# A change to a kernel

A Trainium2 kernel in raw Bass. Each change is traced through the code before it is run; then its result is given, and at the end why.

## The inputs

From the reference program:

~~~python
D_MODEL = 1024
BATCH = 1
SEQ = 256
DEPTH = 1
CONV_WIDTH = D_MODEL
CONV_K = 3
RWKV_HEAD = 64
RWKV_HEADS = D_MODEL // RWKV_HEAD
RWKV_WIDTH = RWKV_HEADS * RWKV_HEAD
DECAY_LORA = 64
AAA_LORA = 64
GATE_LORA = 160
N_EXPERTS = 32
TOP_K = 4
D_FF = D_MODEL
SWIGLU_ALPHA = 1.702
SWIGLU_LIMIT = 7.0
MOE_BLOCK = 256
NORM_EPS = 1e-5
GN_EPS = 64e-5
CONV_COLS = 3 * CONV_WIDTH
RWKV_COLS = 3 * RWKV_WIDTH + DECAY_LORA + AAA_LORA + GATE_LORA
GATE_COLS = 2 * D_MODEL
PROJ_COLS = CONV_COLS + RWKV_COLS + GATE_COLS
kernel_name = "hybrid_conv_rwkv7_moe_block"
_drawn_inputs = setup_inputs
def setup_inputs(seed: int = 0) -> dict:
    key = jax.random.key(seed)
    ks = jax.random.split(key, 24)
    L = DEPTH
    nrm = lambda k, shape, scale: jax.random.normal(k, shape, jnp.float32) * scale
    return {
        "x": nrm(ks[0], (BATCH, SEQ, D_MODEL), 1.0),
        "norm_mix_g": 1.0 + nrm(ks[1], (L, D_MODEL), 0.02),
        "w_in": nrm(ks[2], (L, D_MODEL, PROJ_COLS), D_MODEL ** -0.5),
        "conv_w": nrm(ks[3], (L, CONV_K, CONV_WIDTH), CONV_K ** -0.5),
        "shift_mu": jax.random.uniform(ks[4], (L, RWKV_COLS), jnp.float32),
        "decay_w0": jax.random.uniform(ks[5], (L, RWKV_WIDTH), jnp.float32, minval=-6.0, maxval=-1.0),
        "decay_w2": nrm(ks[6], (L, DECAY_LORA, RWKV_WIDTH), 0.1 * DECAY_LORA ** -0.5),
        "iclr_a0": nrm(ks[7], (L, RWKV_WIDTH), 0.5),
        "iclr_a2": nrm(ks[8], (L, AAA_LORA, RWKV_WIDTH), 0.1 * AAA_LORA ** -0.5),
        "gate_g2": nrm(ks[9], (L, GATE_LORA, RWKV_WIDTH), GATE_LORA ** -0.5),
        "k_k": 0.85 + nrm(ks[10], (L, RWKV_WIDTH), 0.02),
        "k_a": 1.0 + nrm(ks[11], (L, RWKV_WIDTH), 0.02),
        "r_k": nrm(ks[12], (L, RWKV_HEADS, RWKV_HEAD), 0.1),
        "ln_x_g": 1.0 + nrm(ks[13], (L, RWKV_WIDTH), 0.02),
        "ln_x_b": nrm(ks[14], (L, RWKV_WIDTH), 0.01),
        "w_out": nrm(ks[15], (L, D_MODEL, D_MODEL), D_MODEL ** -0.5),
        "norm_ffn_g": 1.0 + nrm(ks[16], (L, D_MODEL), 0.02),
        "router_w": nrm(ks[17], (L, D_MODEL, N_EXPERTS), D_MODEL ** -0.5),
        "router_b": nrm(ks[18], (L, N_EXPERTS), 0.01),
        "exp_w1": nrm(ks[19], (L, N_EXPERTS, D_MODEL, 2 * D_FF), D_MODEL ** -0.5),
        "exp_b1": nrm(ks[20], (L, N_EXPERTS, 2 * D_FF), 0.01),
        "exp_w2": nrm(ks[21], (L, N_EXPERTS, D_FF, D_MODEL), D_FF ** -0.5),
        "exp_b2": nrm(ks[22], (L, N_EXPERTS, D_MODEL), 0.01),
        "norm_final_g": 1.0 + nrm(ks[23], (D_MODEL,), 0.02),
    }
def setup_inputs(seed=0):
    import zlib
    import numpy as np
    out = dict(_drawn_inputs(seed))
    spreads = {}
    factors = {'decay_w2': 8.0,
     'k_k': 3.589,
     'k_a': 4.402,
     'ln_x_g': 3.316,
     'ln_x_b': 5.148,
     'exp_b1': 8.0,
     'exp_b2': 8.0,
     'norm_final_g': 2.9}
    for name, (base, spread) in spreads.items():
        noise = np.random.default_rng([zlib.crc32(name.encode()), seed]).standard_normal(out[name].shape)
        drawn = base * np.exp(spread * noise) if base else spread * noise
        out[name] = __import__('jax').numpy.asarray(drawn.astype(out[name].dtype))
    for name, factor in factors.items():
        out[name] = (out[name] * factor).astype(out[name].dtype)
    return out
~~~

## The kernel

This version passes the check below. Parts that the changes do not touch are left out, as marked.

~~~python
from contextlib import ExitStack
import numpy as np
import concourse.bass as bass
from concourse import mybir
ALU = mybir.AluOpType
ACT = mybir.ActivationFunctionType
F32 = mybir.dt.float32
BF16 = mybir.dt.bfloat16
I32 = mybir.dt.int32
U32 = mybir.dt.uint32
AX_X = mybir.AxisListType.X
P = 128
T = 256
D = 1024
TT = T // P
KT = D // P
HEAD = 64
E = 32
TOP = 4
CAP = 64
NORM_EPS, GN_EPS = 1e-5, 64e-5
ALPHA, LIMIT = 1.702, 7.0
KAPPA = float(np.exp(-0.5))
FAR = 1.0e4
COL_GB, COL_GC, COL_XIN = 0, D, 2 * D
COL_R, COL_K, COL_V = 3 * D, 4 * D, 5 * D
COL_LORA = 6 * D
LORA = 288
COL_GATE_CONV = COL_LORA + LORA
# ... lines 30 to 38 stand in the diff
    _n += _w
NCONST = _n
PARAMS = [("norm_mix_g", 8), ("mu_r", 8), ("mu_k", 8), ("mu_v", 8), ("mu_lora", 3), ("w0", 8), ("a0", 8),
          ("k_k", 8), ("k_a", 8), ("r_k", 8), ("ln_g", 8), ("ln_b", 8), ("conv0", 8), ("conv1", 8), ("conv2", 8)]
P_AT, _n = {}, 0
for _name, _w in PARAMS:
    P_AT[_name] = _n
    _n += _w
NPAR = _n
# ... lines 48 to 63 left out
def build(nc, x, w_in, w_out, norm_ffn_g, norm_final_g, w2, a2, g2, router_w, router_b,
          exp_w1, exp_b1, exp_w2, exp_b2, params, consts, out):
    with ExitStack() as ctx:
        def sb(name, shape, dt=F32):
            return ctx.enter_context(nc.sbuf_tensor(name, shape, dt))
        def sem(name):
            return ctx.enter_context(nc.semaphore(name))
        ring = sb("ring", [P, 16, 2048])
# ... lines 72 to 74 left out
        i_XN, i_CS, i_GC, i_GB, i_SW, i_XI, i_G2, i_TMP, i_BON, i_G = range(10)
        flat = lambda i: work[:, i] if i < 7 else ring[:, 5 + i]
        XN, CS, SW, XI, TMP, BON, G = (arr(flat(i)) for i in (i_XN, i_CS, i_SW, i_XI, i_TMP, i_BON, i_G))
        Y = SW
        N_KEPT = NCONST - 144 - 2 * P
        cst = sb("cst", [P, N_KEPT])
        par = sb("par", [P, NPAR])
        inv = sb("inv", [P, 35])
        col = sb("col", [P, 64])
# ... lines 84 to 88 left out
        left0 = sb("left0", [P, D])
        norm_pick, norm_at = left1[:, 0:144], left1[:, 144:144 + 2 * P]
        zb, ub = left0[:, 0:KT * HEAD], left0[:, KT * HEAD:2 * KT * HEAD]
# ... lines 92 to 94 left out
        dec = sb("dec", [P, KT, NCH - 1])
# ... lines 96 to 102 stand in the diff
        temps = (flat(i_GB), spare, ring[:, 4], ring[:, 5])
        mAT, mA, mA2, mL = ([unit(t, i) for t in temps] for i in range(4))
# ... lines 105 to 113 stand in the diff
        y_squared = sem("y_squared")
        y_var = sem("y_var")
        y_root = sem("y_root")
# ... lines 117 to 123 stand in the diff
        h3_left = sem("h3_left")
        group_in = [sem(f"group_in{i}") for i in range(4)]
        w2_half_in = [sem(f"w2_half_in{i}") for i in range(4)]
# ... lines 127 to 133 stand in the diff
        const_rest = sem("const_rest")
# ... lines 135 to 139 left out
        norm_spread = sem("norm_spread")
# ... lines 141 to 146 left out
        dve_chain = sem("dve_chain")
# ... lines 148 to 154 stand in the diff
        blk_shifted = sem("blk_shifted")
# ... lines 156 to 158 left out
        mu_in = sem("mu_in")
# ... lines 160 to 180 left out
        s_made = sem("s_made")
# ... lines 182 to 190 stand in the diff
        b2_split = sem("b2_split")
        b2_used = sem("b2_used")
# ... lines 193 to 211 stand in the diff
        sig_ready = sem("sig_ready")
# ... lines 213 to 215 left out
        y_ready = sem("y_ready")
# ... lines 217 to 228 left out
        LOADS = [0, 1, 2, 0, 1, 2, 0] + [1, 0] * 5 + [2, 1]
        def chunk(n):
            s = 2 * LOADS[n]
# ... lines 232 to 238 stand in the diff
        kinds = [("shifted", b) for b in range(27)]
# ... lines 240 to 267 left out
        GROUP = [8, 12, 4, 0]
# ... lines 269 to 274 left out
        HB = flat(i_XN).rearrange("p (t d) -> p t d", t=TT)
        HN = flat(i_CS).rearrange("p (t d) -> p t d", t=TT)
        XR = HN
        HNT = arr(flat(i_XI))
# ... lines 279 to 283 left out
        b1s = flat(i_G2)[:, 0:1024].bitcast(BF16)
# ... lines 285 to 289 left out
        actb, actT, yb = (flat(i_SW)[:, 512 * i:512 * i + 512] for i in range(3))
# ... lines 291 to 297 left out
        ge = sb("ge", [P, TT, 8])
        gw = sb("gw", [P, TT, E + 1])
        msk = sb("msk", [P, TT, E], BF16)
        aboveb = flat(i_G2)[:, 1536:1600].bitcast(BF16)
        onesb = flat(i_G2)[:, 1600:1664].bitcast(BF16)
        sel1f = flat(i_G2)[:, 1664:1728]
        gcol = sb("gcol", [P, KT])
        rk = sb("rk", [P, TT, E + 1])
        hot = hots[:].rearrange("p (t e k) -> p t e k", t=TT, k=TOP)
        cnt = sb("cnt", [P, 8])
        rounds = sb("rounds", [P, 1], I32)
        sel = sb("sel", [P, TT, CAP], BF16)
        gsel = gsels[:].rearrange("p (t n) -> p t n", t=TT)
        oh = sb("oh", [3 * E, CAP], BF16)
        block = ctx.enter_context(nc.Block())
        @block.sync
# ... lines 314 to 321 stand in the diff
                    sp.wait_ge(dve_e[3], 11)
                elif n >= 3:
                    sp.wait_ge(blk_done, blocks_until(buffer_before(n)))
                s, _ = chunk_in(n)
                if n < NIN:
                    at = 0
                    for c0, width in stream[n]:
# ... lines 329 to 334 stand in the diff
                                 w_out[0].rearrange("(k p) n -> p k n", p=P)[:, :, c0:c0 + CHUNK]).then_inc(s, 16)
                if n == 1:
                    sp.dma_start(flat(i_GB)[0:64, 0:D], w2[0]).then_inc(lora_in, 16)
                    sp.dma_start(flat(i_GB)[64:128, 0:D], a2[0]).then_inc(lora_in, 16)
                    sp.dma_start(flat(i_GB)[:, D:2 * D], g2[0, 0:P]).then_inc(lora_in, 16)
# ... lines 340 to 350 left out
            def load_w1(e, u, j, half=None):
                src = exp_w1[0, bass.ds(e, 1), j * 4 * P:(j + 1) * 4 * P, :]
                g = group(u, j)
                if half is None:
                    dst = ring[:, GROUP[g]:GROUP[g] + 4, :].rearrange("p s n -> p (s n)")
# ... lines 356 to 361 left out
            def load_w2(e, u, j):
                g = group(u, 2)
                src = exp_w2[0, bass.ds(e, 1), j * 4 * P:(j + 1) * 4 * P, :].rearrange(
                    "a (p s) n -> p (a s n)", s=4)
                dst = ring[:, GROUP[g] + 2 * j:GROUP[g] + 2 * j + 2, :].rearrange("p s n -> p (s n)")
# ... lines 367 to 404 left out
            for t in range(TT):
                sp.wait_ge(out_ready, t + 1)
                sp.dma_start(out[0, t * P:(t + 1) * P, :], HB[:, t, :]).then_inc(out_done, 16)
            sp.wait_ge(out_done, 16 * TT)
# ... lines 409 to 427 stand in the diff
                    kind, m = kinds[b - 2]
# ... lines 429 to 436 left out
            def project(b):
                n, c0, width = blocks[b]
                bank_free(b)
# ... lines 440 to 445 stand in the diff
                last.then_inc(blk_done, 1)
# ... lines 447 to 754 left out
            OUT = ((4, 5), (0, 1))
            def out_product(t, half, k0, n=4):
                s, v = chunk_in(NIN + half)
                pe.wait_ge(s, v)
                for k in range(k0, k0 + n):
                    if t + half == 0:
                        pe.wait_ge(conv_added, k + 1)
# ... lines 762 to 781 stand in the diff
                return last
# ... lines 783 to 802 stand in the diff
            pe.wait_ge(sel_ready, 1)
            for k in range(KT):
# ... lines 805 to 816 stand in the diff
                        for s in range(3):
                            last = mm(ps[6][:, k * CAP:(k + 1) * CAP], H3[:, t, s, every_fourth(k)],
                                      sel[:, t, :], start=t + s == 0, stop=t + s == 3)
# ... lines 820 to 852 stand in the diff
# ... lines 853 to 855 left out
                    for part in range(2):
# ... lines 857 to 868 left out
                    last = nc.tensor.transpose(ps[4][:, c * P:(c + 1) * P], actb[:, every_fourth(c)], C("ident"))
# ... lines 870 to 872 left out
                    last = nc.tensor.transpose(ps[7][:, t * P:(t + 1) * P], gsel[:, t, :], C("ident"))
# ... lines 874 to 880 left out
                for j in range(4):
# ... lines 882 to 885 left out
                    for i in range(2):
                        k = 2 * j + i
                        lhs = actT[:, (k % 4) * P + (k // 4) * CAP:(k % 4) * P + (k // 4) * CAP + CAP]
                        for half in range(2):
                            last = mm(ps[7][64 * half:64 * half + 64, :], lhs,
# ... lines 891 to 896 stand in the diff
                with pe.Fori(0, E // 4) as i:
                    for u in range(4):
                        expert(r, i, u)
            pe.wait_ge(y_ready, n_rounds * E + 1)
            for t in range(TT):
                for half in range(2):
                    last = mm(ps[2 * t + half][:, :], gts[64 * half:64 * half + 64, t * P:(t + 1) * P],
                              yb[64 * half:64 * half + 64, :], start=False, stop=False, skip_group_check=True)
                last.then_inc(last_sum, 1)
# ... lines 906 to 911 stand in the diff
                act.wait_ge(x_in[t], 16)
                af(flat(i_SW)[:, 0:D], flat(i_G2)[:, t * D:(t + 1) * D], ACT.Square,
                   accum_out=col[:, t:t + 1]).then_inc(act_rms, 1)
# ... lines 915 to 928 stand in the diff
                if bias is None:
                    af(o, src, ACT.Copy).then_inc(lora_copied, 1)
                else:
                    af(o, src, ACT.Sigmoid, bias=bias).then_inc(lora_copied, 1)
# ... lines 933 to 938 left out
            act.dma_start(gcol[:], norm_ffn_g[0].rearrange("(k p) -> p k", p=P),
                          allow_slow_non_contiguous=True).then_inc(late_in, 16)
# ... lines 941 to 1007 left out
            def turned(c, i, dst):
                act.wait_ge(pe_f[c], 4 + i)
                af(dst[:, :, toks(c)], by_m(ps[BANK_B[c]][:, :]), ACT.Copy).then_inc(act_f[c], 1)
# ... lines 1011 to 1106 left out
            act.dma_start(gffn, norm_ffn_g[0:1, :].partition_broadcast(P)).then_inc(gffn_in, 16)
# ... lines 1108 to 1112 left out
            take_gc(6)
# ... lines 1114 to 1149 stand in the diff
            part(2, 1)
            act.wait_ge(h3_cast, 6)
            act.dma_start(gfin, norm_final_g.partition_broadcast(P)).then_inc(gfin_in, 16)
            act.wait_ge(rounds_in, 1)
            n_rounds = act.value_load(rounds[0:1, 0:1], min_val=1, max_val=4)
            with act.Fori(0, n_rounds) as r:
                with act.Fori(0, E) as e:
                    it = r * E + e
                    act.wait_ge(glu_ready, it + 1)
                    af(sig, glu, ACT.Sigmoid, scale=ALPHA).then_inc(sig_ready, 1)
                    act.wait_ge(gathered, it + 2)
                    af(xe, ps[6][:, :], ACT.Copy).then_inc(xe_ready, 1)
# ... lines 1162 to 1169 stand in the diff
            ptt, pcp = nc.gpsimd.tensor_tensor, nc.gpsimd.tensor_copy
            by_m = lambda t: t.rearrange("p (m n) -> p m n", m=KT)
            def first_e(c):
                pool.wait_ge(dve_e[c], 1)
# ... lines 1174 to 1180 stand in the diff
            pool.wait_ge(b1_split, 1)
            ptt(b1f[0:nb, :], b1f[0:nb, :], b1s[0:nb, :], ALU.subtract).then_inc(b1_split, 1)
# ... lines 1183 to 1185 left out
            pcp(b1s[E:2 * E, :], b1m[E:2 * E, :]).then_inc(b1_split, 1)
# ... lines 1187 to 1222 left out
            def left(t, s_):
                pool.wait_ge(h3_cast, 3 * t + s_ + 1)
                ptt(h3tmp[t], HN[:, t, :] if s_ == 0 else h3tmp[t], H3[:, t, s_, :], ALU.subtract).then_inc(h3_left, 1)
            left(0, 0)
            left(0, 1)
            pool.wait_ge(wout_done, 2 * TT)
            nc.gpsimd.memset(yb, 0.0).then_inc(y_ready, 1)
            nc.gpsimd.memset(gts, 0.0).then_inc(gt_ready, 1)
# ... lines 1231 to 1239 stand in the diff
            linked = [0]
            def link(ins):
                linked[0] += 1
                ins.then_inc(dve_chain, 1)
                v.wait_ge(dve_chain, linked[0])
            def per_feature(name, n=T):
                return par[:, P_AT[name]:P_AT[name] + KT].unsqueeze(2).to_broadcast([P, KT, n])
            def root_mean(src, dst, signal):
                ts(col[:, dst:dst + 2], col[:, src:src + 2], 1.0 / D, NORM_EPS, ALU.mult, ALU.add).then_inc(signal, 1)
            nc.vector.memset(col[:, 30:31], NORM_EPS)
            link(nc.vector.memset(col[:, 31:32], GN_EPS))
            v.wait_ge(act_rms, 2)
# ... lines 1252 to 1263 stand in the diff
            for i, n in enumerate(("mu_k", "mu_r", "mu_v", "k_a")):
                link(ts(inv[:, 3 + 8 * i:11 + 8 * i], par[:, P_AT[n]:P_AT[n] + 8], -1.0, 1.0, ALU.mult, ALU.add))
            v.sem_inc(dve_rms, 1)
# ... lines 1267 to 1296 left out
            v.sem_inc(dve_step, 1)
            shift(12)
            v.wait_ge(norm_root, 1)
            nc.vector.reciprocal(nrm, nrm).then_inc(norm_inv, 1)
            shift(13)
            v.wait_ge(factor_made, KT)
# ... lines 1303 to 1309 stand in the diff
                    last = tt(KK[:, m, :], KK[:, m, :], ps[4 + g][:, T * i:T * i + T], ALU.mult)
            link(last)
            v.sem_inc(dve_step, 1)
# ... lines 1313 to 1549 left out
            gate_in(7)
# ... lines 1551 to 1564 stand in the diff
            v.wait_ge(gffn_in, 16)
            v.wait_ge(b2_split, 6)
# ... lines 1567 to 1600 stand in the diff
            def pick_gates(e):
                for t in range(TT):
                    ts(gsel[:, t, :], C("slot"), rk[:, t, bass.ds(e, 1)], gw[:, t, bass.ds(e, 1)],
                       ALU.is_equal, ALU.mult).then_inc(gsel_ready, 1)
# ... lines 1605 to 1612 stand in the diff
                link(stt(cnt[:, 5:6], cnt[:, 4:5], float(n * CAP), cnt[:, 5:6], ALU.is_gt, ALU.add))
# ... lines 1614 to 1620 stand in the diff
            for t in range(TT):
# ... lines 1622 to 1629 stand in the diff
                    it = r * E + e
                    v.wait_ge(gathered, it + 1)
                    pick_rows(e + 1)
                    v.wait_ge(w_used, it * 12 + 24)
                    ts(glu, ps[4][:, :], LIMIT, None, ALU.min).then_inc(glu_ready, 1)
                    ts(lin, ps[5][:, :], LIMIT, -LIMIT, ALU.min, ALU.max).then_inc(u_free, 1)
# ... lines 1636 to 1645 left out
                    v.wait_ge(b2_used, it + 1)
                    pick_bias(e + 1)
                    v.wait_ge(w_used, it * 12 + 28)
                    cp(yb, ps[7][:, :]).then_inc(y_ready, 1)
                v.wait_ge(sel_ready, (r + 1) * E + 1)
                v.wait_ge(gsel_ready, (r + 1) * (2 * E) + 2)
# ... lines 1652 to 1671 stand in the diff
# ... lines 1672 to 1679 left out
    parts = [one("norm_mix_g"), mu[0:D], mu[D:2 * D], mu[2 * D:3 * D], lora, one("decay_w0"), one("iclr_a0"),
# ... lines 1681 to 1689 left out
~~~

## The check

Each version is built for the chip and then run in the instruction-level simulator with its race detector on. The run must end, and the outputs must be finite and agree with the reference within bounds. A version can fail by a data race, a semaphore race, a deadlock, NaN or inf, wrong values, a read of memory that it has not written, or a refusal by the build. The simulator fills memory that was never written with NaN and refuses most reads of bytes that still belong to an earlier tile.

## Change 1, to the kernel above

~~~diff
--- before.py
+++ after.py
@@ -30,9 +30,10 @@
 COL_GATE_RWKV = COL_GATE_CONV + D
 CHUNK = 512
 NCH = T // HEAD
-CONSTS = [("ident", P), ("above", P), ("head_ones", P), ("ones", P), ("slot", P), ("expert", E), ("pick", E),
+CONSTS = [("ident", P), ("above", P), ("head_ones", P), ("ones", P), ("slot", P), ("expert", E),
           ("ident64", 64), ("above64", 64), ("above_eq64", 64), ("centre64", 64), ("below8", 64), ("above8", 64),
-          ("pair8", 64), ("pair16", 64), ("pair32", 64), ("norm_pick", 144), ("norm_spread", 2 * P)]
+          ("pair8", 64), ("pair16", 64), ("pair32", 64), ("pick", E + 8),
+          ("norm_pick", 144), ("norm_spread", 2 * P)]
 C_AT, _n = {}, 0
 for _name, _w in CONSTS:
     C_AT[_name] = _n
@@ -96,7 +97,9 @@
         gn = sb("gn", [P, 2, 4, KT])
         C = lambda n, w=P: cst[:, C_AT[n]:C_AT[n] + w]
         pc = lambda n, m, h=P: par[0:h, P_AT[n] + m:P_AT[n] + m + 1]
-        ps = [ctx.enter_context(nc.psum_tensor(f"ps{i}", [P, 512], F32)) for i in range(8)]
+        sums = [ctx.enter_context(nc.psum_tensor(f"sums{t}", [P, D], F32)) for t in range(TT)]
+        ps = [sums[i // 2][:, 512 * (i % 2):512 * (i % 2) + 512] for i in range(4)]
+        ps += [ctx.enter_context(nc.psum_tensor(f"ps{i}", [P, 512], F32)) for i in range(4, 8)]
         UNIT = KT * HEAD
         unit = lambda t, i: t[:, i * UNIT:(i + 1) * UNIT]
         mE, mAK, mRK, mRB = ([unit(t, c) for c in range(NCH)] for t in (ring[:, 11], flat(i_CS), flat(i_TMP), flat(i_GC)))
@@ -105,9 +108,10 @@
         mS, mP, mPT = mAT, mA, mA2
         yt = [unit(flat(i_GB), i) for i in range(2)]
         sq = left1[:, 0:UNIT]
+        ones_row, scale_diag = left0[:, 0:P], left0[:, P:P + T]
         gffn, gfin = flat(i_GB)[:, 1024:2048], flat(i_CS)[:, 0:1024]
         HG = (flat(i_CS)[:, 1024:2048], flat(i_GB)[:, 0:1024])
-        const_in = sem("const_in")
+        par_in = sem("par_in")
         x_in = [sem(f"x_in{t}") for t in range(TT)]
         b1_in = sem("b1_in")
         factors_ready = sem("factors_ready")
@@ -117,7 +121,7 @@
         y_normed = sem("y_normed")
         y_turned = sem("y_turned")
         lora_in = sem("lora_in")
-        slot_in = [sem(f"slot_in{i}") for i in range(12)]
+        slot_in = [sem(f"slot_in{i}") for i in range(3)]
         xres_in = sem("xres_in")
         late_in = sem("late_in")
         h3_cast = sem("h3_cast")
@@ -127,7 +131,6 @@
         gfin_in = sem("gfin_in")
         half_in = {(1, 0): sem("second_half_in"), (1, 1): sem("refill_half_in"), (3, 1): sem("last_half_in")}
         last_sum = sem("last_sum")
-        scaled_on_pool = sem("scaled_on_pool")
         merged = sem("merged")
         y_gated = sem("y_gated")
         hs_copied = sem("hs_copied")
@@ -148,7 +151,9 @@
         act_chain = sem("act_chain")
         act_rms = sem("act_rms")
         dve_rms = sem("dve_rms")
-        xt_ready = sem("xt_ready")
+        ident_in = sem("ident_in")
+        xt_weighted = sem("xt_weighted")
+        ones_made = sem("ones_made")
         xn_ready = sem("xn_ready")
         blk_done = sem("blk_done")
         blk_scaled = sem("blk_scaled")
@@ -182,9 +187,18 @@
         s_taken = sem("s_taken")
         wout_done = sem("wout_done")
         xt_done = sem("xt_done")
-        dve_h = sem("dve_h")
-        act_h = sem("act_h")
-        pe_h = sem("pe_h")
+        rows_added = sem("rows_added")
+        rows_turned = sem("rows_turned")
+        rows_rooted = sem("rows_rooted")
+        half_squares = sem("half_squares")
+        bias_made = sem("bias_made")
+        hn_made = sem("hn_made")
+        hn_weighted = sem("hn_weighted")
+        inv_made = sem("inv_made")
+        routed = sem("routed")
+        ranked = sem("ranked")
+        gaps_made = sem("gaps_made")
+        gates_made = sem("gates_made")
         rounds_in = sem("rounds_in")
         b2_in = sem("b2_in")
         b1_split = sem("b1_split")
@@ -193,19 +207,21 @@
         oh_ready = sem("oh_ready")
         gsel_ready = sem("gsel_ready")
         outs_zeroed = sem("outs_zeroed")
+        outs_seeded = sem("outs_seeded")
+        half_scaled = sem("half_scaled")
+        rows_summed = sem("rows_summed")
         sel1f_ready = sem("sel1f_ready")
         rw_ready = sem("rw_ready")
         gffn_in = sem("gffn_in")
         bf_consts = sem("bf_consts")
-        hnt_half = sem("hnt_half")
+        hnt_dve = sem("hnt_dve")
+        hnt_act = sem("hnt_act")
         sel_ready = sem("sel_ready")
         gathered = sem("gathered")
         gate_turned = sem("gate_turned")
         xe_ready = sem("xe_ready")
-        mask0 = sem("mask0")
-        rank0 = sem("rank0")
+        mask_made = sem("mask_made")
         gt_ready = sem("gt_ready")
-        b1_used = sem("b1_used")
         w_used = sem("w_used")
         u_free = sem("u_free")
         glu_ready = sem("glu_ready")
@@ -232,7 +248,7 @@
             return ring[:, s:s + 2, :].rearrange("p s c -> p (s c)").rearrange("p (k c) -> p k c", k=KT)
         def chunk_in(n):
             parts = [len(stream[i]) if i < NIN else 1 for i in range(n + 1) if LOADS[i] == LOADS[n]]
-            return slot_in[2 * LOADS[n]], 16 * sum(parts)
+            return slot_in[LOADS[n]], 16 * sum(parts)
         def buffer_before(n):
             return max(i for i in range(n) if LOADS[i] == LOADS[n])
         blocks = [(0, 0, P), (0, P, P), (0, 2 * P, 32)]
@@ -314,8 +330,6 @@
         def _(sp):
             for t in range(TT):
                 sp.dma_start(flat(i_G2)[:, t * D:(t + 1) * D], x[0, t * P:(t + 1) * P, :]).then_inc(x_in[t], 16)
-            sp.dma_start(cst[:, 0:P], consts[:, 0:P]).then_inc(const_in, 16)
-            sp.dma_start(par[:], params).then_inc(const_in, 16)
             for n in range(NIN + 2):
                 if n == NIN:
                     sp.wait_ge(dve_e[2], 11)
@@ -329,6 +343,11 @@
                         sp.dma_start(chunk(n)[:, :, at:at + width],
                                      w_in[0].rearrange("(k p) n -> p k n", p=P)[:, :, c0:c0 + width]).then_inc(s, 16)
                         at += width
+                    if n == 0:
+                        mu_tail = P_AT["mu_lora"] + 2
+                        for g in range(4):
+                            sp.dma_start(col[32 * g:32 * g + 32, 40:41], params[0:32, mu_tail:mu_tail + 1],
+                                         allow_slow_non_contiguous=True).then_inc(mu_in, 16)
                 else:
                     c0 = (n - NIN) * CHUNK
                     sp.dma_start(chunk(n)[:, :, :],
@@ -409,19 +428,24 @@
         @block.tensor
         def _(pe):
             mm = nc.tensor.matmul
-            pe.wait_ge(const_in, 32)
-            pe.wait_ge(xt_ready, 2)
-            xs = ring[:, 11]
-            for k in range(KT):
-                if k >= 4:
-                    pe.wait_ge(xn_ready, k - 3)
-                for t in range(TT):
-                    last = nc.tensor.transpose(ps[k % 4][:, t * P:(t + 1) * P],
-                                               xs[:, t * D + k * P:t * D + (k + 1) * P], C("ident"))
-                last.then_inc(xt_done, 1)
+            def turned(j):
+                return ps[j][:, 0:T] if j < 7 else ps[6][:, T:2 * T]
+            pe.wait_ge(ident_in, 16)
+            for t in range(TT):
+                pe.wait_ge(x_in[t], 16)
+                for k in range(KT):
+                    last = nc.tensor.transpose(turned(k)[:, t * P:(t + 1) * P],
+                                               flat(i_G2)[:, t * D + k * P:t * D + (k + 1) * P], C("ident"))
+                    if t == 1:
+                        last.then_inc(xt_done, 1)
+            pe.wait_ge(ones_made, 1)
+            for t in range(TT):
+                pe.wait_ge(dve_rms, t + 2)
+                last = mm(ps[7][:, t * P:(t + 1) * P], ones_row, scale_diag[:, t * P:(t + 1) * P], start=True, stop=True)
+            last.then_inc(norm_spread, 1)
             def bank_free(b):
                 if b < 4:
-                    pe.wait_ge(xn_ready, KT)
+                    pe.wait_ge(xt_weighted, b + 1)
                 elif b < N_FIRST:
                     pe.wait_ge(blk_shifted, b - 3)
                 else:
@@ -440,6 +464,8 @@
                 s, v = chunk_in(n)
                 pe.wait_ge(s, v)
                 for k in range(KT):
+                    if b == 0:
+                        pe.wait_ge(xn_ready, k + 1)
                     for g in range(4 if width == 32 else 1):
                         last = mm(bank_of(b)[width * g:width * g + width, 0:T], chunk(n)[:, k, c0:c0 + width], XN[:, k, :],
                                   start=k == 0, stop=k == KT - 1)
@@ -762,20 +788,19 @@
                     last = mm(ps[OUT[t][half]][:, :], Y[:, k, t * P:(t + 1) * P], chunk(NIN + half)[:, k, :],
                               start=k == 0, stop=k == KT - 1)
                 return last
-            def turn_hb(t):
-                pe.wait_ge(dve_h, (1, 3)[t])
+            def turn_hb(t, half):
+                pe.wait_ge(rows_added, 2 * t + half + 1)
                 if t == 0:
                     pe.wait_ge(y_gated, NCH)
-                for k in range(KT):
-                    last = nc.tensor.transpose(ps[(2, 6)[t] + k // 4][:, (k % 4) * P:(k % 4) * P + P],
+                for k in range(4 * half, 4 * half + 4):
+                    last = nc.tensor.transpose(ps[(2, 6)[t] + half][:, (k % 4) * P:(k % 4) * P + P],
                                                HB[:, t, k * P:(k + 1) * P], C("ident"))
-                    if k % 4 == 3:
-                        last.then_inc(pe_h, 1)
+                last.then_inc(rows_turned, 1)
             def route(t, half):
-                if half == 0:
-                    pe.wait_ge(hnt_half, t + 1)
+                if t == half:
+                    pe.wait_ge(hnt_dve, t + 1)
                 else:
-                    pe.wait_ge(act_h, 2 + 2 * t)
+                    pe.wait_ge(hnt_act, t + 1)
                 for k in range(4 * half, 4 * half + 4):
                     last = mm(ps[4 + t][:, 0:E], HNT[:, k, t * P:(t + 1) * P], rw[:, k, :],
                               start=k == 0, stop=k == KT - 1)
@@ -783,20 +808,23 @@
             out_product(0, 0, 0, 8).then_inc(wout_done, 1)
             out_product(0, 1, 0, 8).then_inc(wout_done, 1)
             out_product(1, 0, 0, 8).then_inc(wout_done, 1)
-            turn_hb(0)
-            out_product(1, 1, 0, 4)
+            turn_hb(0, 0)
+            turn_hb(0, 1)
+            out_product(1, 1, 0, 2)
             pe.wait_ge(rw_ready, 1)
             route(0, 0)
-            route(0, 1).then_inc(pe_h, 1)
-            out_product(1, 1, 4, 4).then_inc(wout_done, 1)
+            route(0, 1).then_inc(routed, 1)
+            out_product(1, 1, 2, 5)
             pe.wait_ge(bf_consts, 2)
-            pe.wait_ge(mask0, 1)
-            mm(ps[4][:, E:2 * E], aboveb, msk[:, 0, :], start=True, stop=True).then_inc(rank0, 1)
+            pe.wait_ge(mask_made, 1)
+            mm(ps[4][:, E:2 * E], aboveb, msk[:, 0, :], start=True, stop=True).then_inc(ranked, 1)
+            out_product(1, 1, 7, 1).then_inc(wout_done, 1)
             pe.wait_ge(wout_done, 2 * TT)
             pe.sem_inc(w_used, 8)
-            turn_hb(1)
+            turn_hb(1, 0)
+            turn_hb(1, 1)
             route(1, 0)
-            route(1, 1).then_inc(pe_h, 1)
+            route(1, 1).then_inc(routed, 1)
             def every_fourth(k):
                 return slice(4 * P * (k // 4) + k % 4, 4 * P * (k // 4 + 1), 4)
             pe.wait_ge(h3_cast, 3)
@@ -805,12 +833,26 @@
                 for s in range(3):
                     mm(ps[6][:, k * CAP:(k + 1) * CAP], H3[:, 0, s, every_fourth(k)], sel[:, 0, :],
                        start=k + s == 0, stop=False, skip_group_check=True)
-            pe.wait_ge(act_h, 4)
-            pe.wait_ge(dve_h, 5)
+            def first_bias(count):
+                pe.wait_ge(oh_ready, count)
+                for part in range(2):
+                    for half in range(2):
+                        mm(ps[4 + part][64 * half:64 * half + 64, :], oh[:, :],
+                           b1s[0:3 * E, part * D + half * 512:part * D + half * 512 + 512],
+                           start=True, stop=False)
+            pe.wait_ge(u_free, 1)
+            first_bias(1)
+            pe.wait_ge(mask_made, 2)
             mm(ps[7][:, E:2 * E], onesb, msk[:, 0, :], start=True, stop=False)
             mm(ps[7][:, E:2 * E], aboveb, msk[:, 1, :], start=False, stop=True)
             mm(ps[7][:, 2 * E:3 * E], onesb, msk[:, 0, :], start=True, stop=False)
-            mm(ps[7][:, 2 * E:3 * E], onesb, msk[:, 1, :], start=False, stop=True).then_inc(pe_h, 1)
+            mm(ps[7][:, 2 * E:3 * E], onesb, msk[:, 1, :], start=False, stop=True).then_inc(ranked, 1)
+            pe.wait_ge(y_ready, 1)
+            pe.wait_ge(gt_ready, 1)
+            zeros = yb.bitcast(BF16)
+            for i in range(4):
+                last = mm(ps[i][:, :], zeros[:, 0:P], zeros[:, 0:512], start=True, stop=True)
+            last.then_inc(outs_zeroed, 1)
             def gather():
                 for k in range(KT):
                     for t in range(TT):
@@ -820,33 +862,21 @@
                 last.then_inc(gathered, 1)
             def combine(count):
                 pe.wait_ge(y_ready, count)
+                pe.wait_ge(outs_seeded, 2 * TT)
                 for t in range(TT):
                     for half in range(2):
                         last = mm(ps[2 * t + half][:, :], gts[64 * half:64 * half + 64, t * P:(t + 1) * P],
                                   yb[64 * half:64 * half + 64, :], start=False, stop=False, skip_group_check=True)
                 last.then_inc(combined, 1)
             pe.wait_ge(sel1f_ready, 1)
+            pe.wait_ge(hn_made, 2)
             for k in range(KT):
                 last = mm(ps[6][:, k * CAP:(k + 1) * CAP], HN[:, 1, every_fourth(k)], sel1f, start=False, stop=k == KT - 1,
                           skip_group_check=True)
             last.then_inc(gathered, 1)
-            pe.wait_ge(y_ready, 1)
-            pe.wait_ge(gt_ready, 1)
-            zeros = yb.bitcast(BF16)
-            for i in range(4):
-                last = mm(ps[i][:, :], zeros[:, 0:P], zeros[:, 0:512], start=True, stop=True)
-            last.then_inc(outs_zeroed, 1)
             def expert(r, i, u):
                 it = r * E + i * 4 + u
                 turn_no = r * (E // 4) + i
-                pe.wait_ge(u_free, it + 1)
-                pe.wait_ge(oh_ready, it + 1)
-                for part in range(2):
-                    for half in range(2):
-                        last = mm(ps[4 + part][64 * half:64 * half + 64, :], oh[:, :],
-                                  b1s[0:3 * E, part * D + half * 512:part * D + half * 512 + 512],
-                                  start=True, stop=False)
-                last.then_inc(b1_used, 1)
                 pe.wait_ge(xe_ready, it + 1)
                 for k in range(8):
                     if k % 4 == 2 and (u, k // 4) in half_in:
@@ -891,6 +921,8 @@
                                       ring[:, slot(u, 8 + j), i * D + half * 512:i * D + half * 512 + 512],
                                       start=False, stop=k == 7)
                     last.then_inc(w_used, 1)
+                pe.wait_ge(u_free, it + 2)
+                first_bias(it + 2)
             pe.wait_ge(rounds_in, 1)
             n_rounds = pe.value_load(rounds[0:1, 0:1], min_val=1, max_val=4)
             with pe.Fori(0, n_rounds) as r:
@@ -906,6 +938,8 @@
         @block.scalar
         def _(act):
             af = nc.scalar.activation
+            act.dma_start(cst[:, 0:P], consts[:, 0:P]).then_inc(ident_in, 16)
+            act.dma_start(par[:], params).then_inc(par_in, 16)
             act.wait_ge(dve_chain, 1)
             af(gn[:, 0, 0, 0:1], col[:, 31:32], ACT.Sqrt)
             for t in range(TT):
@@ -915,14 +949,12 @@
                 act.wait_ge(act_rms, t + 1)
             act.wait_ge(dve_rms, 1)
             af(col[:, 4:6], col[:, 2:4], ACT.Sqrt).then_inc(act_rms, 1)
-            mu_tail = P_AT["mu_lora"] + 2
-            for g in range(4):
-                act.dma_start(col[32 * g:32 * g + 32, 40:41], params[0:32, mu_tail:mu_tail + 1],
-                              allow_slow_non_contiguous=True).then_inc(mu_in, 16)
+            act.wait_ge(par_in, 16)
             for k in range(KT):
                 act.wait_ge(xt_done, k + 1)
-                af(XN[:, k, :], ps[k % 4][:, 0:T], ACT.Copy, scale=pc("norm_mix_g", k)).then_inc(xn_ready, 1)
-            act.wait_ge(dve_rms, 3)
+                src = ps[k][:, 0:T] if k < 7 else ps[6][:, T:2 * T]
+                af(XN[:, k, :], src, ACT.Copy, scale=pc("norm_mix_g", k)).then_inc(xt_weighted, 1)
+            act.wait_ge(dve_rms, 4)
             def take_lora(i, dst, bias=None):
                 act.wait_ge(lora_done, i + 1)
                 o, src = dst[:, i // 2 % KT if i < 2 * KT else i % KT, :], ps[4 + i % 4][:, 0:T]
@@ -1114,36 +1146,42 @@
             take_gc(7)
             gate_conv(6)
             gate_conv(7)
-            def root_of_squares(t, src, dst, squared, ready, n, signal):
-                act.wait_ge(ready, n)
-                af(squared[:, t, :], HB[:, t, :], ACT.Square, accum_out=col[:, src + t:src + t + 1]).then_inc(act_chain, 1)
-                squares[0] += 1
-                act.wait_ge(act_chain, squares[0])
-                af(col[:, dst + t:dst + t + 1], col[:, src + t:src + t + 1], ACT.Sqrt, scale=1.0 / D,
-                   bias=col[:, 30:31]).then_inc(signal, 1)
-            squares = [0]
             GC_rows = flat(i_GC).rearrange("p (t d) -> p t d", t=TT)
             def part(s_, t):
                 if s_ == 0:
-                    act.wait_ge(dve_h, 2 + 2 * t)
+                    act.wait_ge(hn_made, t + 1)
                 else:
                     act.wait_ge(h3_left, 2 * t + s_)
                 af(H3[:, t, s_, :], HN[:, t, :] if s_ == 0 else h3tmp[t], ACT.Copy).then_inc(h3_cast, 1)
-            def take_hb(t):
-                act.wait_ge(pe_h, 3 * t + 2)
-                af(HNT[:, 4:8, t * P:(t + 1) * P],
-                   ps[(2, 6)[t] + 1][:, :].rearrange("p (k n) -> p k n", k=4), ACT.Copy).then_inc(act_h, 1)
+            def take_hb(t, half):
+                act.wait_ge(rows_turned, 2 * t + half + 1)
+                af(HNT[:, 4 * half:4 * half + 4, t * P:(t + 1) * P],
+                   ps[(2, 6)[t] + half][:, :].rearrange("p (k n) -> p k n", k=4), ACT.Copy).then_inc(hnt_act, 1)
+            def square_half(half):
+                act.wait_ge(rows_added, 3 + half)
+                af(flat(i_GC)[:, 1536:2048], HB[:, 1, 512 * half:512 * half + 512], ACT.Square,
+                   accum_out=col[:, 32 + half:33 + half]).then_inc(half_squares, 1)
             act.wait_ge(b2_split, 6)
-            root_of_squares(0, 8, 12, HN, dve_h, 1, act_h)
-            take_hb(0)
+            act.wait_ge(rows_added, 2)
+            af(HN[:, 0, :], HB[:, 0, :], ACT.Square, accum_out=col[:, 8:9]).then_inc(act_chain, 1)
+            act.wait_ge(act_chain, 1)
+            af(col[:, 12:13], col[:, 8:9], ACT.Sqrt, scale=1.0 / D, bias=col[:, 30:31]).then_inc(rows_rooted, 1)
+            take_hb(0, 1)
             part(0, 0)
+            square_half(0)
             part(1, 0)
-            root_of_squares(1, 8, 12, HN, dve_h, 3, act_h)
-            take_hb(1)
             part(2, 0)
+            take_hb(1, 0)
+            square_half(1)
+            act.wait_ge(half_squares, 2)
+            act.wait_ge(bias_made, 1)
+            af(col[:, 13:14], col[:, 33:34], ACT.Sqrt, scale=1.0 / D, bias=col[:, 34:35]).then_inc(rows_rooted, 1)
+            act.wait_ge(hn_weighted, 2)
+            act.wait_ge(inv_made, 1)
+            af(HN[:, 1, :], HN[:, 1, :], ACT.Copy, scale=col[:, 15:16]).then_inc(hn_made, 1)
             part(0, 1)
-            act.wait_ge(dve_h, 6)
-            af(ge[:, :, 0:TOP], ge[:, :, 0:TOP], ACT.Exp).then_inc(act_h, 1)
+            act.wait_ge(gaps_made, 1)
+            af(ge[:, :, 0:TOP], ge[:, :, 0:TOP], ACT.Exp).then_inc(gates_made, 1)
             act.wait_ge(gathered, 1)
             af(xe, ps[6][:, :], ACT.Copy).then_inc(xe_ready, 1)
             part(1, 1)
@@ -1162,8 +1200,21 @@
                     act.wait_ge(act_turned, it + 1)
                     af(actT, ps[4][:, :], ACT.Copy).then_inc(at_ready, 1)
             af(gn[:, 0, 0, 0:1], col[:, 31:32], ACT.Sqrt)
-            for t in range(TT):
-                root_of_squares(t, 16, 20, GC_rows, dve_h, 8 + t, act_h)
+            def square_half(t, half):
+                act.wait_ge(last_sum, t + 1)
+                if not half:
+                    act.wait_ge(half_scaled, 2 * t + 1)
+                af(GC_rows[:, t, 512 * half:512 * half + 512], ps[2 * t + half], ACT.Square,
+                   accum_out=col[:, 32 + 2 * t + half:33 + 2 * t + half]).then_inc(half_squares, 1)
+            def root_rows(t):
+                act.wait_ge(rows_summed, t + 1)
+                af(col[:, 20 + t:21 + t], col[:, 36 + t:37 + t], ACT.Sqrt, scale=1.0 / D, bias=col[:, 30:31]).then_inc(rows_rooted, 1)
+            square_half(0, 1)
+            square_half(0, 0)
+            square_half(1, 1)
+            root_rows(0)
+            square_half(1, 0)
+            root_rows(1)
         @block.gpsimd
         def _(pool):
             nb = 3 * E
@@ -1174,7 +1225,9 @@
                 ptt(by_m(mE[c]), by_m(mAT[c]), C("ident64", 64).unsqueeze(1).to_broadcast([P, KT, HEAD]),
                     ALU.add).then_inc(e1_made[c], 1)
             per_feature = lambda name: par[:, P_AT[name]:P_AT[name] + KT].unsqueeze(2).to_broadcast([P, KT, T])
-            pool.wait_ge(xt_ready, 2)
+            nc.gpsimd.memset(ones_row, 1.0).then_inc(ones_made, 1)
+            pool.wait_ge(xt_done, KT)
+            pool.wait_ge(act_rms, 2)
             pool.wait_ge(const_rest, 32)
             pool.wait_ge(b1_in, 48)
             pcp(b1s[0:nb, :], b1f[0:nb, :]).then_inc(b1_split, 1)
@@ -1231,9 +1284,6 @@
             pool.wait_ge(sel1f_ready, 1)
             left(1, 0)
             left(1, 1)
-            pool.wait_ge(dve_h, 9)
-            pool.wait_ge(gfin_in, 16)
-            ptt(HG[1], HB[:, 1, :], gfin, ALU.mult).then_inc(scaled_on_pool, 1)
         @block.vector
         def _(v):
             tt, ts, stt, cp = nc.vector.tensor_tensor, nc.vector.tensor_scalar, nc.vector.scalar_tensor_tensor, nc.vector.tensor_copy
@@ -1252,12 +1302,14 @@
             root_mean(0, 2, dve_rms)
             v.wait_ge(act_rms, 3)
             link(nc.vector.reciprocal(col[:, 6:8], col[:, 4:6]))
+            v.wait_ge(ident_in, 16)
             for t in range(TT):
-                last = ts(ring[:, 11, t * D:(t + 1) * D], flat(i_G2)[:, t * D:(t + 1) * D], col[:, 6 + t:7 + t], None, ALU.mult)
-                last.then_inc(xt_ready, 1)
-            v.wait_ge(xt_ready, 2)
-            v.sem_inc(dve_rms, 1)
-            v.wait_ge(const_in, 32)
+                ts(scale_diag[:, t * P:(t + 1) * P], C("ident"), col[:, 6 + t:7 + t], None, ALU.mult).then_inc(dve_rms, 1)
+            v.wait_ge(norm_spread, 1)
+            for k in range(KT):
+                v.wait_ge(xt_weighted, k + 1)
+                tt(XN[:, k, :], XN[:, k, :], ps[7][:, 0:T], ALU.mult).then_inc(xn_ready, 1)
+            v.wait_ge(par_in, 16)
             link(ts(inv[:, 0:2], par[:, P_AT["mu_lora"]:P_AT["mu_lora"] + 2], -1.0, 1.0, ALU.mult, ALU.add))
             v.wait_ge(mu_in, 64)
             link(ts(inv[:, 2:3], col[:, 40:41], -1.0, 1.0, ALU.mult, ALU.add))
@@ -1303,7 +1355,7 @@
             v.wait_ge(key_made, KT)
             link(tt(Kt, Kt, G, ALU.mult))
             shift(14)
-            v.wait_ge(norm_spread, 1)
+            v.wait_ge(norm_spread, 2)
             for i in range(2):
                 for g in range(4):
                     m = 4 * i + g
@@ -1551,14 +1603,16 @@
             gate_conv(7)
             add_conv(7)
             def choose(t):
-                v.wait_ge(pe_h, 3 * t + 3)
+                v.wait_ge(routed, t + 1)
                 link(stt(lg[:, t, :], ps[4 + t][:, 0:E], col[:, 14 + t:15 + t], rb, ALU.mult, ALU.add))
+                if t:
+                    v.sem_inc(u_free, 1)
                 link(nc.vector.max(mx[:, t, :], lg[:, t, :]))
                 link(nc.vector.max_index(mi[:, t, :], mx[:, t, :], lg[:, t, :]))
                 link(cp(mif[:, t, :], mi[:, t, :]))
                 link(tt(hot[:, t], C("expert", E).unsqueeze(2).to_broadcast([P, E, TOP]),
                         mif[:, t, 0:TOP].unsqueeze(1).to_broadcast([P, E, TOP]), ALU.is_equal))
-                link(nc.vector.tensor_reduce(msk[:, t, :], hot[:, t], AX_X, ALU.max))
+                nc.vector.tensor_reduce(msk[:, t, :], hot[:, t], AX_X, ALU.max).then_inc(mask_made, 1)
             OUT = ((4, 5), (0, 1))
             v.wait_ge(xres_in, 16 * TT)
             v.wait_ge(late_in, 16 * 3)
@@ -1567,34 +1621,45 @@
             def add_rows(t, half):
                 s_ = slice(512 * half, 512 * half + 512)
                 v.wait_ge(wout_done, 2 * t + half + 1)
-                return tt(HB[:, t, s_], XR[:, t, s_], ps[OUT[t][half]][:, :], ALU.add)
-            def norm_rows(t):
-                v.wait_ge(pe_h, 3 * t + 1)
-                cp(HNT[:, 0:4, t * P:(t + 1) * P],
-                   ps[(2, 6)[t]][:, :].rearrange("p (k n) -> p k n", k=4)).then_inc(hnt_half, 1)
-                v.wait_ge(act_h, 1 + 2 * t)
-                link(nc.vector.reciprocal(col[:, 14 + t:15 + t], col[:, 12 + t:13 + t]))
-                stt(HN[:, t, :], HB[:, t, :], col[:, 14 + t:15 + t], gffn, ALU.mult, ALU.mult).then_inc(dve_h, 1)
+                tt(HB[:, t, s_], XR[:, t, s_], ps[OUT[t][half]][:, :], ALU.add).then_inc(rows_added, 1)
+            def take_hb(t, half):
+                v.wait_ge(rows_turned, 2 * t + half + 1)
+                cp(HNT[:, 4 * half:4 * half + 4, t * P:(t + 1) * P],
+                   ps[(2, 6)[t] + half][:, :].rearrange("p (k n) -> p k n", k=4)).then_inc(hnt_dve, 1)
+            def weigh(half):
+                s_ = slice(512 * half, 512 * half + 512)
+                v.wait_ge(rows_added, 3 + half)
+                tt(HN[:, 1, s_], HB[:, 1, s_], gffn[:, s_], ALU.mult).then_inc(hn_weighted, 1)
+            def rank(t, bank):
+                v.wait_ge(mask_made, t + 1)
+                link(ts(rk[:, t, 0:E], msk[:, t, :], -FAR, FAR, ALU.mult, ALU.add))
+                v.wait_ge(ranked, t + 1)
+                link(tt(rk[:, t, 0:E], rk[:, t, 0:E], ps[bank][:, E:2 * E], ALU.add))
             add_rows(0, 0)
-            add_rows(0, 1).then_inc(dve_h, 1)
-            norm_rows(0)
+            add_rows(0, 1)
+            take_hb(0, 0)
+            v.wait_ge(rows_rooted, 1)
+            link(nc.vector.reciprocal(col[:, 14:15], col[:, 12:13]))
+            stt(HN[:, 0, :], HB[:, 0, :], col[:, 14:15], gffn, ALU.mult, ALU.mult).then_inc(hn_made, 1)
             add_rows(1, 0)
+            weigh(0)
+            v.wait_ge(half_squares, 1)
+            ts(col[:, 34:35], col[:, 32:33], 1.0 / D, NORM_EPS, ALU.mult, ALU.add).then_inc(bias_made, 1)
             choose(0)
-            v.sem_inc(mask0, 1)
-            add_rows(1, 1).then_inc(dve_h, 1)
-            link(ts(rk[:, 0, 0:E], msk[:, 0, :], -FAR, FAR, ALU.mult, ALU.add))
-            v.wait_ge(rank0, 1)
-            link(tt(rk[:, 0, 0:E], rk[:, 0, 0:E], ps[4][:, E:2 * E], ALU.add))
+            rank(0, 4)
             ts(sel[:, 0, :], C("slot", CAP), rk[:, 0, 0:1], None, ALU.is_equal).then_inc(sel_ready, 1)
-            norm_rows(1)
+            ts(oh[:], C("ones", CAP)[0:3 * E], cst[0:3 * E, C_AT["pick"]:C_AT["pick"] + 1], None, ALU.mult).then_inc(oh_ready, 1)
+            add_rows(1, 1)
+            take_hb(1, 1)
+            weigh(1)
+            v.wait_ge(rows_rooted, 2)
+            nc.vector.reciprocal(col[:, 15:16], col[:, 13:14]).then_inc(inv_made, 1)
+            v.wait_ge(inv_made, 1)
             choose(1)
-            v.sem_inc(dve_h, 1)
-            v.sem_inc(u_free, 1)
+            rank(1, 7)
+            ts(sel1f, C("slot", CAP), rk[:, 1, 0:1], None, ALU.is_equal).then_inc(sel1f_ready, 1)
             link(tt(ge[:, :, 0:TOP], mx[:, :, 0:TOP], mx[:, :, 0:1].to_broadcast([P, TT, TOP]), ALU.subtract))
-            v.sem_inc(dve_h, 1)
-            link(ts(rk[:, 1, 0:E], msk[:, 1, :], -FAR, FAR, ALU.mult, ALU.add))
-            v.wait_ge(pe_h, 7)
-            link(tt(rk[:, 1, 0:E], rk[:, 1, 0:E], ps[7][:, E:2 * E], ALU.add))
+            v.sem_inc(gaps_made, 1)
             def pick_rows(e):
                 tt(sel[:], C("slot", CAP).unsqueeze(1).to_broadcast([P, TT, CAP]),
                    rk[:, :, bass.ds(e, 1)].to_broadcast([P, TT, CAP]), ALU.is_equal).then_inc(sel_ready, 1)
@@ -1605,8 +1670,6 @@
             def pick_bias(e):
                 ts(oh[:], C("ones", CAP)[0:3 * E], cst[0:3 * E, bass.ds(e + C_AT["pick"], 1)], None,
                    ALU.mult).then_inc(oh_ready, 1)
-            ts(sel1f, C("slot", CAP), rk[:, 1, 0:1], None, ALU.is_equal).then_inc(sel1f_ready, 1)
-            pick_bias(0)
             link(nc.vector.tensor_reduce(cnt[:, 4:5], ps[7][:, 2 * E:3 * E], AX_X, ALU.max))
             link(ts(cnt[:, 5:6], cnt[:, 4:5], float(CAP), 1.0, ALU.is_gt, ALU.add))
             for n in range(2, T // CAP):
@@ -1614,7 +1677,7 @@
             link(cp(rounds[:], cnt[:, 5:6]))
             v.sem_inc(rounds_in, 1)
             link(ts(rk[:, :, E:E + 1], rk[:, :, 0:1], -float(CAP), None, ALU.add))
-            v.wait_ge(act_h, 5)
+            v.wait_ge(gates_made, 1)
             link(nc.vector.tensor_reduce(cnt[:, 0:TT], ge[:, :, 0:TOP], AX_X, ALU.add))
             link(nc.vector.reciprocal(cnt[:, 2:2 + TT], cnt[:, 0:TT]))
             link(tt(ge[:, :, 0:TOP], ge[:, :, 0:TOP], cnt[:, 2:2 + TT].unsqueeze(2).to_broadcast([P, TT, TOP]), ALU.mult))
@@ -1622,8 +1685,11 @@
                 link(tt(hot[:, t], hot[:, t], ge[:, t, 0:TOP].unsqueeze(1).to_broadcast([P, E, TOP]), ALU.mult))
             link(nc.vector.tensor_reduce(gw[:, :, 0:E], hot, AX_X, ALU.add))
             link(cp(gw[:, :, E:E + 1], gw[:, :, 0:1]))
-            v.sem_inc(dve_h, 1)
             pick_gates(0)
+            v.wait_ge(outs_zeroed, 1)
+            for t in range(TT):
+                for half in range(2):
+                    cp(ps[2 * t + half], HB[:, t, 512 * half:512 * half + 512]).then_inc(outs_seeded, 1)
             n_rounds = v.value_load(rounds[0:1, 0:1], min_val=1, max_val=4)
             with v.Fori(0, n_rounds) as r:
                 with v.Fori(0, E) as e:
@@ -1652,20 +1718,28 @@
                 ts(rk[:], rk[:], -float(CAP), None, ALU.add).then_inc(round_ready, 1)
                 v.wait_ge(round_ready, r + 1)
             v.wait_ge(gfin_in, 16)
-            for t in range(TT):
+            def scale_half(t, half):
+                s_ = slice(512 * half, 512 * half + 512)
                 v.wait_ge(last_sum, t + 1)
-                for half in range(2):
-                    s_ = slice(512 * half, 512 * half + 512)
-                    last = tt(HB[:, t, s_], HB[:, t, s_], ps[2 * t + half][:, :], ALU.add)
-                last.then_inc(dve_h, 1)
-            v.wait_ge(dve_h, 8)
-            link(tt(HG[0], HB[:, 0, :], gfin, ALU.mult))
-            for t in range(TT):
-                v.wait_ge(act_h, 6 + t)
+                if half:
+                    v.wait_ge(half_squares, 2 * t + 3)
+                tt(HG[t][:, s_], ps[2 * t + half], gfin[:, s_], ALU.mult).then_inc(half_scaled, 1)
+            def scale_rows(t):
+                v.wait_ge(rows_rooted, TT + t + 1)
                 link(nc.vector.reciprocal(col[:, 22 + t:23 + t], col[:, 20 + t:21 + t]))
-                if t:
-                    v.wait_ge(scaled_on_pool, 1)
+                v.wait_ge(half_scaled, 2 * t + 2)
                 ts(HB[:, t, :], HG[t], col[:, 22 + t:23 + t], None, ALU.mult).then_inc(out_ready, 1)
+            def sum_row(t):
+                v.wait_ge(half_squares, 2 * t + 4)
+                tt(col[:, 36 + t:37 + t], col[:, 32 + 2 * t:33 + 2 * t], col[:, 33 + 2 * t:34 + 2 * t], ALU.add).then_inc(rows_summed, 1)
+            scale_half(0, 0)
+            scale_half(0, 1)
+            sum_row(0)
+            scale_half(1, 0)
+            scale_rows(0)
+            scale_half(1, 1)
+            sum_row(1)
+            scale_rows(1)
 _DIRECT = ["x", "w_in", "w_out", "norm_ffn_g", "norm_final_g", "decay_w2", "iclr_a2", "gate_g2", "router_w",
            "router_b", "exp_w1", "exp_b1", "exp_w2", "exp_b2"]
 def kernel(**inputs):
~~~

### Trace

1. Inventory, in diff order.
 - `CONSTS`: "pick" moves and becomes `E + 8` wide.
 - PSUM: `sums[t]` are [P, 1024]; `ps[0..3]` are views of them.
 - `ones_row` and `scale_diag` lie in `left0`.
 - Semaphores: several renamed or split, `slot_in` 12 to 3.
 - SP: constant loads go to ACT, the four `mu_in` loads come to SP.
 - PE head: raw x transposed into banks 0-6, a spread product into bank 7.
 - PE route: `turn_hb` by half, `first_bias` hoisted, zeroing moved earlier, `outs_seeded`.
 - ACT: weighting of XN, half squares, HN row 1, final half squares.
 - Pool: `ones_made`, new waits before `b1s`, `HG[1]` product removed.
 - DVE: spread multiply, `rank`, `weigh`, seeding, new tail.

2. Constants. `N_KEPT = NCONST - 144 - 2 * P` still ends before "norm_pick". The first use is `cst[0:3 * E, C_AT["pick"]:...+1]`, inside the kept part. The lines filling "pick" are left out, so column E is not known. `pick_bias(e + 1)` at e = 31 reads it, and it matters only for a second round. With 256 tokens, top 4 of 32 experts, the mean load is 32 against CAP 64, so one round is likely.

3. Load waits. Who orders `par`? ACT has `act.wait_ge(par_in, 16)` before `pc("norm_mix_g", k)`, DVE waits `par_in` before `inv`, and PE gets it through `xn_ready`, which follows `xt_weighted`. `ident_in` is awaited by PE and DVE. `chunk_in` and its load both use `slot_in[LOADS[n]]`, indices 0 to 2. `mu_in` reaches 64 with the DVE wait at 64.

4. Head semaphores. `dve_rms`: `root_mean` gives 1, the two diagonals 2 and 3, the later `sem_inc` 4. PE waits 2 and 3; ACT waits 4 before `take_lora`. `norm_spread` is 1 after the spread, so the later DVE wait at 2 is right for one more increment. The product ones.T @ diag gives the token scale on every partition, and `XN * ps[7][:, 0:T]` matches the XN layout.

5. Who overwrites x in `flat(i_G2)`? Pool writes `b1s` after `pool.wait_ge(xt_done, KT)` (PE reads done) and `act_rms` 2 (both Squares done). DVE no longer reads x there.

6. Bank reuse in the head. Block 0 waits `xt_weighted` 1 and per k `xn_ready` k+1. Banks 4-7 are next used for lora products, which need shifted blocks, hence all eight `xn_ready`. But bank 6 holds two tiles, k = 6 in [0:256] and k = 7 in [256:512]. ACT at k = 6 waits only `xt_done` 7, while PE may be writing k = 7, t = 1 into that bank. The bytes are disjoint, so no data is confused. The Trainium skill's PSUM page says two engines on one bank and quadrant at once collide even at other columns. Do they meet in time? ACT first does the second Square (about 1.1 µs), waits on the mean, does a Sqrt, then six copies of about 0.4 µs. PE has eight transposes after x row 1 arrives. PE should finish first, though no semaphore says so. This stays an open risk.

7. Row phase, first tile. `rows_added` 1, 2 release `turn_hb(0, 0)` and `(0, 1)` into banks 2 and 3. `route(0,0)` needs `hnt_dve` 1, `route(0,1)` needs `hnt_act` 1. ACT's Square into HN row 0 waits `rows_added` 2, so XR row 0 is consumed. DVE writes HN row 0 after `rows_rooted` 1.

8. Second tile. `weigh(0)` overwrites HN[:,1,0:512] after `rows_added` 3; the unread XR half is the other 512. `half_squares` 1 precedes `bias_made`; Sqrt waits 2 and `bias_made`, giving sqrt((s0+s1)/D+eps). `hn_weighted` 2 and `inv_made` precede the in-place scale, then `hn_made` 2. The dump `flat(i_GC)[:, 1536:2048]` follows all `conv_added`; other tenants of GC stand in left-out lines.

9. Cycle check. DVE `rank(0, 4)` waits `ranked` 1; PE needs `mask_made` 1, from `choose(0)`, and `bf_consts` 2. Products k = 0-1, 2-6, 7 make the full eight with start at 0 and stop at 7. `add_rows(1,1)` then has `wout_done` 4; `rows_turned` 4 needs `rows_added` 4, issued before it. `route(1,0)` takes `hnt_act` 2, `route(1,1)` `hnt_dve` 2. Pool's `left(0,*)` depends only on ACT casts, so `y_ready` arrives. No cycle appears.

10. `first_bias(1)`: `u_free` 1 comes after the linked read of bank 5 and after `rank(0,4)` read bank 4. Bank 7 rank sums wait `mask_made` 2, after `take_hb(1,1)`. In expert it = 0, `u_free` becomes 2 at `lin`, and `oh_ready` 2 follows `b2_used` 1; PE has issued both before `first_bias(2)`. The transposed activation in bank 4 must be copied before w2 products read `actT`. At it = 31 the waits are 33 and 33, both reached. The next `pick_bias` waits a `b2_used` later in PE order than this bias read.

11. Seeding. The four zero matmuls with start=True set written-bits over banks 0-3. DVE copies HB after `outs_zeroed`, and `combine` waits `outs_seeded` 4. By the PSUM page, engine writes leave the bits alone, so the later matmuls add onto the seed.

12. Tail. `half_squares` goes 3 for (0,1), 4 for (0,0), 5 for (1,1), 6 for (1,0). DVE waits 3 for bank 1, 5 for bank 3; ACT waits `half_scaled` 1 for bank 0, 3 for bank 2. Every shared bank is ordered. `sum_row` waits 4 and 6, `rows_rooted` reaches 3 and 4. Columns 32-37 are disjoint from 20-23 and 40. HG[0] overwrites HN row 1, read last long before.

13. Weighing. Arithmetic, counts and deadlock checks close. The riskiest access is ACT's read of bank 6 at k = 6 beside PE's k = 7 write, held apart by timing and by column only. `act.wait_ge(xt_done, k + 1)` closes the data dependence. If the detector judges banks by ordering alone, the failure would be B; otherwise a pass is the forecast.

Verdict before the run: it passes the check (chance of passing: 66 in 100).

### Result

The version failed with a data race.

~~~text
PsumBankConflict: PSUM bank conflict (core 0): Activation READ(ps6) and the earlier PE WRITE(ps6) both use PSUM bank 6, partitions 0-31, and nothing orders them: the earlier instruction is PE instruction #16 and engine Activation is only synchronized with PE instructions through #15.
Prior Instruction I-560 :  PE Matmult out=[dt.float32@ps6_set+384:[[512, 128], [1, 128]]] in=[dt.float32@cst_set:[[1288, 128], [1, 128]], dt.float32@work_set+14208:[[14336, 128], [1, 128]]] start_tensor_calc=True stop_tensor_calc=True is_transpose=True tile_size=(128, 128) tile_position=(0, 0)  update:S[xt_done]++1
Current Instruction I-4202 : ACT Activation wait:S[xt_done]>=7 out=[dt.float32@work_set+1536:[[14336, 128], [1, 256]]] in=[dt.float32@ps6_set:[[512, 128], [1, 256]], 0, dt.float32@par_set+6:[[115, 128], [1, 1]], 0] func=ActivationFunctionType.Copy  update:S[xt_weighted]++1
~~~

## Trying a fix

Step 6 found this: ACT, waiting `xt_done` 7 for tile 6, is ordered through PE #15, while #16, tile 7, writes `ps6_set+384`. Tile 6's copy must wait for all eight increments; tile 7's already does. Other printed bank hand-overs show no such gap.

~~~diff
--- before.py
+++ after.py
@@ -952,5 +952,5 @@
             act.wait_ge(par_in, 16)
             for k in range(KT):
-                act.wait_ge(xt_done, k + 1)
+                act.wait_ge(xt_done, k + 1 if k < 6 else KT)
                 src = ps[k][:, 0:T] if k < 7 else ps[6][:, T:2 * T]
                 af(XN[:, k, :], src, ACT.Copy, scale=pc("norm_mix_g", k)).then_inc(xt_weighted, 1)
~~~

The copy of tile 6 now follows the eighth `xt_done`, after PE's last write to bank 6, so the reported pair is ordered. PE raises that count without waiting for any copy, so no cycle arises. Copies 0 to 5 have banks of their own. The remaining risk is a second fault hidden behind this early stop: the dump in `flat(i_GC)`, `ones_row` in `left0`, or the hoisted bias read, whose left-out neighbours are unseen. Chance of passing: 73 in 100.

The patched version passed the check.

The run confirms that the order added before tile 6's copy is enough for the check; the patched version was not run on a chip. The patch cures the fault: both copies out of bank 6 now follow PE's last transpose into it. The try's "must wait for all eight increments" is stricter than the rule: PE could instead have waited for tile 6's copy before the last transpose, or tile 7 could have had a bank of its own. The patch gives up only the overlap of tile 6's copy with the transpose of tile 7's second half, and all of change 1 stays. The hidden faults that the forecast feared did not show.

## Why change 1 failed

The rule is in the message and in the Trainium skill's PSUM page: two engines on one bank and quadrant must be ordered, whatever the addresses. The kernel before the change put one tile in each bank and reused a bank only after `xn_ready` `k - 3`.

On a chip an actual overlap raises `PSUM_COLLISION` and can corrupt the read. Whether these two overlap depends on timing; ACT is likely well behind PE by k = 6. Not run on a chip.

The trace in hindsight. Step 6 found the missing order, then weakened it with timing: "PE should finish first, though no semaphore says so." Its "The bytes are disjoint, so no data is confused" is false if the accesses overlap in time: by the PSUM page a colliding read can return wrong data at disjoint columns too. Step 13 wrote that `act.wait_ge(xt_done, k + 1)` "closes the data dependence", which is true of the data but gives no order on the bank, and it left a failure only "if the detector judges banks by ordering alone".

The check runs with a race detector on, and the PSUM page says to guard by bank and quadrant, not by address. With those, the missing edge was already the verdict. The copies' speed, about 0.4 µs each, and the Square's 1.1 µs bear only on whether a chip run would collide.

The semaphore counts of steps 4, 9, 10 and 12 recount correctly, and the patched version passed with them unchanged. Step 12 applied the bank rule properly to banks 0 to 3 in the tail, by ordering, which is the standard that step 6 should have kept.

To carry over. When a change packs two tiles into one PSUM bank, check that every access by one engine is ordered, before or after, with every access by another engine to the same bank and quadrant. Here that means that tile 6's copy comes after PE's last transpose into the bank, or that this transpose waits for the copy. Disjoint columns and favourable timing do not supply that order.
